# Start of the adaLN modulation phase: loading and transposing the small vectors, and the matmuls that form the first 2048 modulation columns

A Trainium2 kernel in Tile, reviewed for correctness before it was run.

## The reference

~~~python
import math
import jax, jax.numpy as jnp
from jax import lax
import numpy as np
D_MODEL = 1024
BATCH = 1
SEQ = 1024
DEPTH = 1
GRID_W = 64
CTX_LEN = 256
BLK = 128
WINDOW = 128
ROPE_BASE = 10000.0
EPS = 1e-6
NEG = -1e30
A_HEADS = 8
A_KV = 2
A_DH = 64
B_GROUPS = 4
B_DG = 64
B_CHUNK = 128
C_HEADS = 4
C_DQ = 32
C_DV = 64
D_MIX = A_HEADS * A_DH + B_GROUPS * B_DG + C_HEADS * C_DV
OFF_AQ = 0
OFF_AK = OFF_AQ + A_HEADS * A_DH
OFF_AV = OFF_AK + A_KV * A_DH
OFF_BU = OFF_AV + A_KV * A_DH
OFF_BV = OFF_BU + B_GROUPS * B_DG
OFF_CQ = OFF_BV + B_GROUPS * B_DG
OFF_CK = OFF_CQ + C_HEADS * 2 * C_DQ
OFF_CV = OFF_CK + C_HEADS * 2 * C_DQ
D_IN = OFF_CV + C_HEADS * C_DV
MOE_GROUPS = 4
MOE_PER_GROUP = 4
N_EXPERTS = MOE_GROUPS * MOE_PER_GROUP
MOE_TOPK = 2
D_EXPERT = 512
kernel_name = 'hybrid_parallel_group_dit_block'
def rmsnorm(x, g):
    xf = x.astype(jnp.float32)
    y = xf * lax.rsqrt(jnp.mean(xf * xf, axis=-1, keepdims=True) + EPS)
    return (y * g.astype(jnp.float32)).astype(x.dtype)
def axial_rope(x, rows, cols):
    dh = x.shape[-1]
    n = dh // 4
    inv = ROPE_BASE ** (-jnp.arange(n, dtype=jnp.float32) / n)
    xf = x.astype(jnp.float32)
    def rot(xp, pos):
        ang = pos[:, None] * inv
        cs = jnp.cos(ang)[None, :, None, :]
        sn = jnp.sin(ang)[None, :, None, :]
        x1, x2 = xp[..., :n], xp[..., n:]
        return jnp.concatenate([x1 * cs - x2 * sn, x1 * sn + x2 * cs], axis=-1)
    out = jnp.concatenate([rot(xf[..., :2 * n], rows), rot(xf[..., 2 * n:], cols)], axis=-1)
    return out.astype(x.dtype)
def _sink_probs(scores, sink):
    m = sink
    for s in scores:
        m = jnp.maximum(m, jnp.max(s, axis=-1, keepdims=True))
    es = [jnp.exp(s - m) for s in scores]
    den = jnp.exp(sink - m)
    for e in es:
        den = den + jnp.sum(e, axis=-1, keepdims=True)
    return [e / den for e in es]
def window_sink_attn(q, k, v, kc, vc, sink):
    Bn, S, Hq, dh = q.shape
    Hkv = k.shape[2]
    G = Hq // Hkv
    nb = S // BLK
    scale = dh ** -0.5
    qb = q.reshape(Bn, nb, BLK, Hkv, G, dh)
    def band(t):
        tp = jnp.pad(t, ((0, 0), (BLK, BLK), (0, 0), (0, 0))).reshape(Bn, nb + 2, BLK, Hkv, dh)
        return jnp.concatenate([tp[:, :-2], tp[:, 1:-1], tp[:, 2:]], axis=2)
    kb, vb = band(k), band(v)
    s_loc = jnp.einsum('bnqhgd,bnkhd->bnhgqk', qb, kb).astype(jnp.float32) * scale
    bi = jnp.arange(nb)[:, None, None]
    qpos = bi * BLK + jnp.arange(BLK)[None, :, None]
    kpos = (bi - 1) * BLK + jnp.arange(3 * BLK)[None, None, :]
    mask = (jnp.abs(kpos - qpos) <= WINDOW) & (kpos >= 0) & (kpos < S)
    s_loc = jnp.where(mask[None, :, None, None], s_loc, NEG)
    s_ctx = jnp.einsum('bnqhgd,bchd->bnhgqc', qb, kc).astype(jnp.float32) * scale
    p_loc, p_ctx = _sink_probs([s_loc, s_ctx], sink.astype(jnp.float32).reshape(Hkv, G, 1, 1))
    o = (jnp.einsum('bnhgqk,bnkhd->bnqhgd', p_loc.astype(v.dtype), vb)
         + jnp.einsum('bnhgqc,bchd->bnqhgd', p_ctx.astype(v.dtype), vc))
    return o.reshape(Bn, S, Hq * dh)
def ctx_sink_attn(qc, kc, vc, sink):
    Bn, L, Hq, dh = qc.shape
    Hkv = kc.shape[2]
    G = Hq // Hkv
    qg = qc.reshape(Bn, L, Hkv, G, dh)
    s = jnp.einsum('bqhgd,bkhd->bhgqk', qg, kc).astype(jnp.float32) * dh ** -0.5
    (p,) = _sink_probs([s], sink.astype(jnp.float32).reshape(Hkv, G, 1, 1))
    o = jnp.einsum('bhgqk,bkhd->bqhgd', p.astype(vc.dtype), vc)
    return o.reshape(Bn, L, Hq * dh)
def chunk_gmlp(u, v, ws, bs, gtok):
    Bn, L, _ = u.shape
    nc = L // B_CHUNK
    u = jax.nn.gelu(u).reshape(Bn, nc, B_CHUNK, B_GROUPS, B_DG)
    vf = jax.nn.gelu(v).astype(jnp.float32).reshape(Bn, nc, B_CHUNK, B_GROUPS, B_DG)
    mu = jnp.mean(vf, axis=-1, keepdims=True)
    var = jnp.mean(jnp.square(vf - mu), axis=-1, keepdims=True)
    vn = ((vf - mu) * lax.rsqrt(var + EPS) * gtok.astype(jnp.float32)).astype(u.dtype)
    s = jnp.einsum('gpq,bnqgd->bnpgd', ws, vn) + bs.T[:, :, None]
    return (u * s).reshape(Bn, L, B_GROUPS * B_DG)
def _diff_core(q1, q2, k1, k2, v, lam):
    scale = C_DQ ** -0.5
    p1 = jax.nn.softmax(jnp.einsum('bqhd,bkhd->bhqk', q1, k1).astype(jnp.float32) * scale, axis=-1)
    p2 = jax.nn.softmax(jnp.einsum('bqhd,bkhd->bhqk', q2, k2).astype(jnp.float32) * scale, axis=-1)
    w = p1 - lam * p2
    return jnp.einsum('bhqk,bkhe->bqhe', w.astype(v.dtype), v)
def diff_attn(q1, q2, k1, k2, v, lam):
    Bn, Lq, H, dq = q1.shape
    nb = Lq // BLK
    qb1 = q1.reshape(Bn, nb, BLK, H, dq).swapaxes(0, 1)
    qb2 = q2.reshape(Bn, nb, BLK, H, dq).swapaxes(0, 1)
    out = lax.map(lambda qs: _diff_core(qs[0], qs[1], k1, k2, v, lam), (qb1, qb2))
    return out.swapaxes(0, 1).reshape(Bn, Lq, H, v.shape[-1])
def diff_out(o, gsub, lam_init):
    Bn, L, H, dv = o.shape
    return (rmsnorm(o, gsub) * (1.0 - lam_init)).reshape(Bn, L, H * dv)
def token_mixers(h, hc, w_in, w_out, sink, ws, bs, gtok, gsub, lam, lam_init, rows, cols, ctx_out):
    Bn, S, _ = h.shape
    Lc = hc.shape[1]
    p = h @ w_in
    def heads(lo, hi, n, d):
        return p[..., lo:hi].reshape(Bn, S, n, d)
    def cproj(lo, hi, n, d):
        return (hc @ w_in[:, lo:hi]).reshape(Bn, Lc, n, d)
    qa = axial_rope(heads(OFF_AQ, OFF_AK, A_HEADS, A_DH), rows, cols)
    ka = axial_rope(heads(OFF_AK, OFF_AV, A_KV, A_DH), rows, cols)
    va = heads(OFF_AV, OFF_BU, A_KV, A_DH)
    ka_c = cproj(OFF_AK, OFF_AV, A_KV, A_DH)
    va_c = cproj(OFF_AV, OFF_BU, A_KV, A_DH)
    ya = window_sink_attn(qa, ka, va, ka_c, va_c, sink)
    yb = chunk_gmlp(p[..., OFF_BU:OFF_BV], p[..., OFF_BV:OFF_CQ], ws, bs, gtok)
    qd = axial_rope(heads(OFF_CQ, OFF_CK, 2 * C_HEADS, C_DQ), rows, cols).reshape(Bn, S, C_HEADS, 2, C_DQ)
    kd = axial_rope(heads(OFF_CK, OFF_CV, 2 * C_HEADS, C_DQ), rows, cols).reshape(Bn, S, C_HEADS, 2, C_DQ)
    vd = heads(OFF_CV, D_IN, C_HEADS, C_DV)
    kd_c = cproj(OFF_CK, OFF_CV, 2 * C_HEADS, C_DQ).reshape(Bn, Lc, C_HEADS, 2, C_DQ)
    vd_c = cproj(OFF_CV, D_IN, C_HEADS, C_DV)
    k1 = jnp.concatenate([kd_c[..., 0, :], kd[..., 0, :]], axis=1)
    k2 = jnp.concatenate([kd_c[..., 1, :], kd[..., 1, :]], axis=1)
    vall = jnp.concatenate([vd_c, vd], axis=1)
    yc = diff_out(diff_attn(qd[..., 0, :], qd[..., 1, :], k1, k2, vall, lam), gsub, lam_init)
    y = jnp.concatenate([ya, yb, yc], axis=-1) @ w_out
    if not ctx_out:
        return y, None
    ya_c = ctx_sink_attn(cproj(OFF_AQ, OFF_AK, A_HEADS, A_DH), ka_c, va_c, sink)
    yb_c = chunk_gmlp(hc @ w_in[:, OFF_BU:OFF_BV], hc @ w_in[:, OFF_BV:OFF_CQ], ws, bs, gtok)
    qd_c = cproj(OFF_CQ, OFF_CK, 2 * C_HEADS, C_DQ).reshape(Bn, Lc, C_HEADS, 2, C_DQ)
    yc_c = diff_out(diff_attn(qd_c[..., 0, :], qd_c[..., 1, :], kd_c[..., 0, :], kd_c[..., 1, :], vd_c, lam), gsub, lam_init)
    y_c = jnp.concatenate([ya_c, yb_c, yc_c], axis=-1) @ w_out
    return y, y_c
def hier_moe(h, w_rg, b_rg, w_re, b_re, w_gate, w_up, w_down):
    Bn, L, D = h.shape
    t = h.reshape(-1, D)
    pg = jax.nn.softmax((t @ w_rg).astype(jnp.float32) + b_rg.astype(jnp.float32), axis=-1)
    ptop, gsel = lax.top_k(pg, 1)
    le = ((t @ w_re).astype(jnp.float32) + b_re.astype(jnp.float32)).reshape(-1, MOE_GROUPS, MOE_PER_GROUP)
    le_g = jnp.sum(le * jax.nn.one_hot(gsel[:, 0], MOE_GROUPS, dtype=jnp.float32)[:, :, None], axis=1)
    lv, li = lax.top_k(le_g, MOE_TOPK)
    w = jax.nn.softmax(lv, axis=-1) * ptop
    eid = gsel * MOE_PER_GROUP + li
    gates = jnp.sum(jax.nn.one_hot(eid, N_EXPERTS, dtype=jnp.float32) * w[..., None], axis=1)
    y = jnp.zeros(t.shape, jnp.float32)
    for e in range(N_EXPERTS):
        he = jax.nn.silu(t @ w_gate[e]) * (t @ w_up[e])
        y = y + gates[:, e:e + 1] * (he @ w_down[e]).astype(jnp.float32)
    return y.astype(h.dtype).reshape(Bn, L, D)
def setup_inputs(seed: int = 0) -> dict:
    key = jax.random.key(seed)
    ks = jax.random.split(key, 32)
    def nrm(k, shape, s):
        return jax.random.normal(k, shape, jnp.float32) * s
    D = D_MODEL
    return {
        'x': nrm(ks[0], (BATCH, SEQ, D), 1.0),
        'c': nrm(ks[1], (BATCH, D), 1.0),
        'ctx': nrm(ks[2], (BATCH, CTX_LEN, D), 1.0),
        'c_ctx': nrm(ks[3], (D,), 1.0),
        'w_ada': nrm(ks[4], (DEPTH, D, 6 * D), 0.2 * D ** -0.5),
        'b_ada': nrm(ks[5], (DEPTH, 6 * D), 0.01),
        'g_mix': 1.0 + nrm(ks[6], (DEPTH, D), 0.01),
        'w_in': nrm(ks[7], (DEPTH, D, D_IN), D ** -0.5),
        'sink': nrm(ks[8], (DEPTH, A_HEADS), 0.5),
        'ws_tok': nrm(ks[9], (DEPTH, B_GROUPS, B_CHUNK, B_CHUNK), B_CHUNK ** -0.5),
        'bs_tok': 1.0 + nrm(ks[10], (DEPTH, B_GROUPS, B_CHUNK), 0.02),
        'g_tok': 1.0 + nrm(ks[11], (DEPTH, B_GROUPS, B_DG), 0.01),
        'lam_q1': nrm(ks[12], (DEPTH, C_DQ), 0.1),
        'lam_k1': nrm(ks[13], (DEPTH, C_DQ), 0.1),
        'lam_q2': nrm(ks[14], (DEPTH, C_DQ), 0.1),
        'lam_k2': nrm(ks[15], (DEPTH, C_DQ), 0.1),
        'g_sub': 1.0 + nrm(ks[16], (DEPTH, C_DV), 0.01),
        'w_out': nrm(ks[17], (DEPTH, D_MIX, D), D_MIX ** -0.5),
        'g_ffn': 1.0 + nrm(ks[18], (DEPTH, D), 0.01),
        'w_rg': nrm(ks[19], (DEPTH, D, MOE_GROUPS), D ** -0.5),
        'b_rg': nrm(ks[20], (DEPTH, MOE_GROUPS), 0.01),
        'w_re': nrm(ks[21], (DEPTH, D, N_EXPERTS), D ** -0.5),
        'b_re': nrm(ks[22], (DEPTH, N_EXPERTS), 0.01),
        'w_gate': nrm(ks[23], (DEPTH, N_EXPERTS, D, D_EXPERT), D ** -0.5),
        'w_up': nrm(ks[24], (DEPTH, N_EXPERTS, D, D_EXPERT), D ** -0.5),
        'w_down': nrm(ks[25], (DEPTH, N_EXPERTS, D_EXPERT, D), D_EXPERT ** -0.5),
        'g_final': 1.0 + nrm(ks[26], (D,), 0.01),
    }
def reference(x, c, ctx, c_ctx, w_ada, b_ada, g_mix, w_in, sink, ws_tok, bs_tok, g_tok,
              lam_q1, lam_k1, lam_q2, lam_k2, g_sub, w_out, g_ffn, w_rg, b_rg, w_re, b_re,
              w_gate, w_up, w_down, g_final):
    S = x.shape[1]
    ROWS = S // GRID_W
    rows = jnp.repeat(jnp.arange(ROWS, dtype=jnp.float32), GRID_W)
    cols = jnp.broadcast_to(jnp.arange(GRID_W, dtype=jnp.float32)[None, :], (ROWS, GRID_W)).reshape(-1)
    xc = ctx
    for l in range(DEPTH):
        last = l == DEPTH - 1
        mod = jax.nn.silu(c) @ w_ada[l] + b_ada[l]
        modc = jax.nn.silu(c_ctx) @ w_ada[l] + b_ada[l]
        sh1, sc1, gt1, sh2, sc2, gt2 = jnp.split(mod[:, None, :], 6, axis=-1)
        csh1, csc1, cgt1, csh2, csc2, cgt2 = jnp.split(modc[None, None, :], 6, axis=-1)
        lam_init = 0.8 - 0.6 * math.exp(-0.3 * l)
        lam = (jnp.exp(jnp.sum(lam_q1[l].astype(jnp.float32) * lam_k1[l].astype(jnp.float32)))
               - jnp.exp(jnp.sum(lam_q2[l].astype(jnp.float32) * lam_k2[l].astype(jnp.float32))) + lam_init)
        h = rmsnorm(x, g_mix[l]) * (1.0 + sc1) + sh1
        hc = rmsnorm(xc, g_mix[l]) * (1.0 + csc1) + csh1
        y, y_c = token_mixers(h, hc, w_in[l], w_out[l], sink[l], ws_tok[l], bs_tok[l], g_tok[l],
                              g_sub[l], lam, lam_init, rows, cols, not last)
        x = x + gt1 * y
        h2 = rmsnorm(x, g_ffn[l]) * (1.0 + sc2) + sh2
        x = x + gt2 * hier_moe(h2, w_rg[l], b_rg[l], w_re[l], b_re[l], w_gate[l], w_up[l], w_down[l])
        if not last:
            xc = xc + cgt1 * y_c
            hc2 = rmsnorm(xc, g_ffn[l]) * (1.0 + csc2) + csh2
            xc = xc + cgt2 * hier_moe(hc2, w_rg[l], b_rg[l], w_re[l], b_re[l], w_gate[l], w_up[l], w_down[l])
    return rmsnorm(x, g_final)
_drawn_inputs = setup_inputs
def setup_inputs(seed=0):
    import zlib
    import numpy as np
    out = dict(_drawn_inputs(seed))
    spreads = {}
    factors = {'ctx': 4.906,
     'c_ctx': 5.163,
     'b_ada': 6.364,
     'g_mix': 8.0,
     'sink': 8.0,
     'bs_tok': 8.0,
     'g_tok': 8.0,
     'lam_q1': 64.0,
     'lam_k1': 8.0,
     'lam_q2': 8.0,
     'lam_k2': 8.0,
     'g_sub': 8.0,
     'g_ffn': 8.0,
     'b_rg': 8.0,
     'b_re': 25.726,
     'g_final': 30.957}
    for name, (base, spread) in spreads.items():
        noise = np.random.default_rng([zlib.crc32(name.encode()), seed]).standard_normal(out[name].shape)
        drawn = base * np.exp(spread * noise) if base else spread * noise
        out[name] = __import__('jax').numpy.asarray(drawn.astype(out[name].dtype))
    for name, factor in factors.items():
        out[name] = (out[name] * factor).astype(out[name].dtype)
    return out
~~~

## The kernel before

This version passed the check below.

Parts that the change does not touch are left out, as marked.

~~~python
import math
from contextlib import ExitStack
import numpy as np
import concourse.bass as bass
import concourse.tile as tile
from concourse import mybir
from concourse._compat import with_exitstack
from concourse.masks import make_identity
F32 = mybir.dt.float32
F32R = mybir.dt.float32r
BF = mybir.dt.bfloat16
I32 = mybir.dt.int32
AF = mybir.ActivationFunctionType
OP = mybir.AluOpType
AX = mybir.AxisListType
PSUM = bass.MemoryType.PSUM
D = 1024
SEQ = 1024
CTX = 256
KD = D // 128
NT = SEQ // 128
NC_T = CTX // 128
EPS = 1e-6
KEYS = {}
SLOW, SLOWA = (2, 4, 6, 8, 10, 14, 16, 18, 20, 22, 24, 26, 28, 30), ((0, 4), (1, 1), (1, 2), (1, 3), (1, 4), (2, 2), (2, 3), (3, 1), (3, 3), (5, 0), (5, 1), (5, 2), (5, 3), (6, 0), (6, 2), (6, 3), (7, 1), (7, 3), (9, 1), (9, 2), (9, 3), (10, 0), (10, 2), (10, 3), (11, 2), (11, 4), (12, 2), (13, 2), (13, 3), (14, 1), (14, 2), (14, 4), (15, 0), (15, 4))
SHIFT = dict(weight=0.000291, ae=-858.79, af=-29721.2, ah=-37410, al=610.22, am=482.41, ap=1217.85, aph=-594.85,
             apl=-16920.8, at=2.44, c0=-335.75, cb=569.1, ce=-704.63, cj=-20453.7, cm=-991.15, cp=1.93, cs=-55994.2,
             ct=650.55, cv=-221, d1=-60016.7, d2=393.4, d3=-32485.4, f1=-851.48, f2=-14469.6, hn=1616.94,
             ho=-2941.09, k0e=-14433.7, k0h=-25612, k0l=-13650, k0t=-30113.2, kae=2968.94, kah=2398.94, kal=-17121.3,
# ... lines 30 to 39 left out
XG, AH = (24, 28), 5
FIN, FINF, LATE = 480, 4, 1
NW, NR, NF, NH = 19, 4, 4, 2
POOLED = (5, 15)
STRIDE = 1408
CAPS = [320, 192, 192, 192, 192, 192] + [128] * 7 + [64] * 3
AGAIN, LAGR = (0, 3, 4), 8.8
FIRST = 2
POOLED0, SLOWH = (6, 9, 10, 11, 13, 15, 18, 19), (3,)
CUT, EARLY, EARLY_SIZES = 6, 192, [128, 64]
ORDER = [0, 9, 13, 8, 3, 10, 4, 5, 1, 6, 14, 2, 7, 15, 12, 11]
DBG = []
STOP = None
class Plan:
    LAT = 0.04
    RESULT = dict(PE=0.17, ACT=0.11, DVE=0.08, POOL=0.04, SP=0.0)
    WINDOW, LITTLE, MUCH = 3.4133, 0.5, 0.92
    def __init__(self, rings):
        self.rings, self.steps, self.W, self.R, self.slot, self.taken, self.dma = rings, [], {}, {}, {}, {}, []
        self.port = []
    def add(self, engine, us, key, run, r=(), w=(), after=(), dma=None, port=False):
        i = len(self.steps)
        self.dma.append(dma if dma is None or isinstance(dma, tuple) else (dma, 1.2, 0.8))
# ... lines 63 to 69 left out
    def order(self):
        n, weight = len(self.steps), self.shift["weight"]
        rank = [weight * (s[2][0] + self.shift.get(s[2][1], 0.0)) for s in self.steps]
        deps, allocs, succ = [set() for _ in range(n)], [None] * n, [[] for _ in range(n)]
        for i, (_, _, _, _, r, w, after) in enumerate(self.steps):
            for v in r:
                deps[i].update(x for x in self.W.get(v, ()) if x != i)
# ... lines 77 to 91 left out
        def room(i):
            best, engine = None, self.steps[i][0]
            for s, v in enumerate(held[allocs[i][0]]):
                users = self.R.get(v, []) + self.W.get(v, [])
                if all(begin[x] is not None for x in users):
# ... lines 97 to 100 left out
        def roll():
            share = clock["busy"] / self.WINDOW
            if clock["full"] and share < self.LITTLE:
                clock["full"] = False
            elif not clock["full"] and share > self.MUCH:
                clock["full"] = True
# ... lines 107 to 121 left out
        while ready:
            best = None
            for i in ready:
# ... lines 125 to 128 left out
                if best is not None and t + rank[i] > best[0]:
                    continue
                s = None
                if allocs[i]:
                    rm = room(i)
                    if rm is None:
                        continue
                    t, s = max(t, rm[0]), rm[1]
                c = (t + rank[i], i, t, s)
# ... lines 138 to 171 left out
def block_kernel(ctx: ExitStack, tc: tile.TileContext, A, out):
    nc = tc.nc
    def dump(name, ap):
        if name in DBG:
            d = nc.dram_tensor("dbg_" + name, list(ap.shape), F32, kind="ExternalOutput").ap()
            nc.sync.dma_start(d, ap)
    consts = ctx.enter_context(tc.tile_pool(name="consts", bufs=1))
    dram = ctx.enter_context(tc.tile_pool(name="dram", bufs=1, space=bass.MemoryType.DRAM))
    ident = consts.tile([128, 128], F32)
    make_identity(nc, ident)
    table = dram.tile([16 * STRIDE, 2], F32)
    h2d = dram.tile([SEQ, D], F32)
    accd = dram.tile([SEQ, D], F32)
    mrow = dram.tile([4, D], F32)
    bud = dram.tile([128, NT, 256], F32)
    extrad = dram.tile([32, 2], I32)
    rc = ctx.enter_context(tc.tile_pool(name="rc", bufs=1))
    tokid = rc.tile([128, NT], I32)
    nc.gpsimd.iota(tokid, pattern=[[128, NT]], base=0, channel_multiplier=1)
    estep = rc.tile([128, 16], F32)
    nc.gpsimd.iota(estep, pattern=[[STRIDE, 16]], base=0, channel_multiplier=0, allow_small_or_imprecise_dtypes=True)
    w4 = rc.tile([128, 4], F32)
    nc.gpsimd.iota(w4, pattern=[[-1, 4]], base=4, channel_multiplier=0, allow_small_or_imprecise_dtypes=True)
    selsum = rc.tile([128, 16], F32)
    nc.vector.memset(selsum, 0.0)
    pA = ExitStack()
    projA = pA.enter_context(tc.tile_pool(name="projA", bufs=1))
    kv = projA.tile([128, 2560], F32, tag="kv", name="kv")
    ka = kv[:, 0:1280].rearrange("p (c n) -> p c n", c=10)
    va = kv[:, 1280:2560].rearrange("p (c n) -> p c n", c=10)
    bu = projA.tile([128, NT, 256], F32, tag="bu", name="bu")
    yc = projA.tile([128, NT, 256], F32, tag="yc", name="yc")
    shared = projA.tile([128, 4096], F32, tag="shared", name="hctx")
    pC = ExitStack()
    projC = pC.enter_context(tc.tile_pool(name="projC", bufs=1))
    kc = projC.tile([128, 4, 10, 64], F32)
    vc = [projC.tile([128, n, 256], F32, tag=t, name=t) for n, t in ((8, "vc"), (2, "vcB"))]
    qc = projC.tile([128, 4, NT, 64], F32, tag="qc", name="qc")
    bv = yc
    with ExitStack() as p1:
        hpool = p1.enter_context(tc.tile_pool(name="hpool", bufs=1))
        hH = hpool.tile([128, KD, SEQ], F32R)
        hL = hpool.tile([128, KD, SEQ], F32R)
        hc = shared.rearrange("p (a k t) -> p a k t", a=2, k=KD).bitcast(F32R)
        wraw = p1.enter_context(tc.tile_pool(name="wraw", bufs=6))
        wspl = p1.enter_context(tc.tile_pool(name="wspl", bufs=9))
        rope = p1.enter_context(tc.tile_pool(name="rope", bufs=1))
        work = p1.enter_context(tc.tile_pool(name="work1", bufs=2))
        psA = p1.enter_context(tc.tile_pool(name="psA", bufs=3, space=PSUM))
        def split_piece(w, slow=False):
            h = wspl.tile([128, 512], F32R, name="wh")
            l = wspl.tile([128, 512], F32R, name="wl")
# ... lines 224 to 229 left out
        early = (early * 2)[:32]
        def load_piece(c0, k, src="w_in"):
            w = early.pop(0) if early else wraw.tile([128, 512], F32, name="wr")
            nc.sync.dma_start(w, A[src][0, k * 128:(k + 1) * 128, c0:c0 + 512])
            return w
        def load_group(c0):
            return [split_piece(load_piece(c0, k)) for k in range(KD)]
        with ExitStack() as p0:
            stage = p0.enter_context(tc.tile_pool(name="stage", bufs=2))
            psT = p0.enter_context(tc.tile_pool(name="psT", bufs=2, space=PSUM))
            psM = p0.enter_context(tc.tile_pool(name="psM", bufs=2, space=PSUM))
            ahead = [load_piece(0, k, "w_ada") for k in range(AH)]
            rows = stage.tile([48, 128], F32, bufs=1)
            nc.sync.dma_start(rows[0:8], A["c"].rearrange("a (k p) -> (a k) p", p=128))
            nc.sync.dma_start(rows[8:16], A["c_ctx"].rearrange("(k p) -> k p", p=128))
            nc.sync.dma_start(rows[16:32], A["b_ada"][0:1, 0:2048].rearrange("a (k p) -> (a k) p", p=128))
            nc.sync.dma_start(rows[32:40], A["g_mix"].rearrange("a (k p) -> (a k) p", p=128))
            nc.sync.dma_start(rows[40:44], A["bs_tok"][0])
            nc.sync.dma_start(rows[44:48], A["bs_tok"][0])
            pr = psT.tile([128, 512], F32, name="pT")
            nc.tensor.transpose(pr[:, :48], rows, ident[:48, :48])
            cols = consts.tile([128, 48], F32)
            nc.vector.tensor_copy(cols, pr[:, :48])
            cs = consts.tile([128, 16], F32)
            nc.scalar.activation(cs, cols[:, 0:16], AF.Silu)
            cs2 = cs.rearrange("p (j k) -> p k j", j=2)
            csx = stage.tile([128, KD, 4], F32R, bufs=1)
            nc.vector.tensor_copy(csx[:, :, 0:2], cs2)
            nc.vector.tensor_sub(csx[:, :, 2:4], cs2, f32(csx[:, :, 0:2]))
            def load_x(tt):
                x = stage.tile([128, D], F32, name="x")
                src = A["ctx"][0, tt * 128:(tt + 1) * 128] if tt < 2 else A["x"][0, (tt - 2) * 128:(tt - 1) * 128]
                nc.sync.dma_start(x, src)
                junk = stage.tile([128, D], BF, name="junk", bufs=1)
                st = stage.tile([128, 4], F32, name="st", bufs=3)
                nc.scalar.activation(junk, x, AF.Square, accum_out=st[:, 0:1])
                nc.vector.tensor_scalar(st[:, 1:2], st[:, 0:1], 1.0 / D, EPS, op0=OP.mult, op1=OP.add)
                nc.scalar.activation(st[:, 2:3], st[:, 1:2], AF.Sqrt)
                nc.vector.reciprocal(st[:, 3:4], st[:, 2:3])
                nc.vector.tensor_scalar(x, x, st[:, 3:4], None, op0=OP.mult)
                return x
            pc = psA.tile([128, 512], F32, name="acc")
            mcol = consts.tile([128, 2, 16], F32)
            acol = consts.tile([128, 2, KD], F32)
            xs = {}
            def take_x(i):
                if i in XG:
                    xs[len(xs)] = load_x(len(xs))
            for g in range(4):
                pm = psM.tile([4, 512], F32, name="pm")
                for k in range(KD):
                    take_x(g * KD + k)
                    h, l = split_piece(ahead.pop(0) if ahead else load_piece(g * 512, k, "w_ada"))
                    turns = [(pm, csx[:, k, :], h), (pm[0:2], csx[:, k, 0:2], l)]
                    for i, (o, c, x) in enumerate(turns if k < KD - 1 else turns[::-1]):
                        nc.tensor.matmul(o, lhsT=c, rhs=x, start=(k + i == 0), stop=(k + i == KD))
                if g == 3:
                    raw_c = []
                    for k in range(KD):
                        take_x(4 * KD + k)
                        raw_c.append((load_piece(1536, k), k % 2 == 1))
                mr = stage.tile([4, 512], F32, name="mr", tag="hf", bufs=1)
                nc.vector.tensor_copy(mr, pm)
                for n in range(4):
                    nc.tensor.transpose(pc[:, g * 16 + n * 4:g * 16 + n * 4 + 4], mr[:, n * 128:(n + 1) * 128], ident[:4, :4])
                chunk = slice(g * 4, g * 4 + 4)
                parts = pc[:, g * 16:g * 16 + 16].rearrange("p (n i j) -> p i j n", i=2, j=2)
                nc.vector.tensor_tensor(mcol[:, :, chunk], parts[:, 0],
                                        cols[:, None, 16 + g * 4:20 + g * 4].to_broadcast([128, 2, 4]), op=OP.add)
                nc.vector.tensor_add(mcol[:, :, chunk], mcol[:, :, chunk], parts[:, 1])
                if g > 1:
                    kk = slice(g * 4 - 8, g * 4 - 4)
                    nc.vector.scalar_tensor_tensor(acol[:, :, kk], mcol[:, :, chunk], 1.0,
                                                   cols[:, None, 24 + g * 4:28 + g * 4].to_broadcast([128, 2, 4]),
                                                   op0=OP.add, op1=OP.mult)
            tab = rope.tile([128, NT, 192], F32)
            nc.vector.tensor_copy(tab[:, 0, 0:1], acol[:, 0, 0:1])
            nc.sync.dma_start(tab, A["rope"])
            for tt in range(10):
                x = xs[tt] if tt in xs else load_x(tt)
                j = 1 if tt < 2 else 0
                for half in range(2):
                    pt = psT.tile([128, 512], F32, name="pT")
                    for i in range(4):
                        k = half * 4 + i
                        nc.tensor.transpose(pt[:, i * 128:(i + 1) * 128], x[:, k * 128:(k + 1) * 128], ident)
                    hf = stage.tile([128, 4, 128], F32, name="hf", tag="hf", bufs=1)
                    for i in range(4):
# ... lines 318 to 320 left out
                    if tt + half == 0:
                        group_c = [split_piece(*w) for w in raw_c]
                    if tt < 2:
                        dh = hc[:, 0, half * 4:half * 4 + 4, tt * 128:(tt + 1) * 128]
# ... lines 325 to 331 left out
        def rotate(dst, p, t, dh, off):
# ... lines 333 to 336 left out
            t2 = work.tile([128, 512], F32, name="rt")[:, :heads * dh]
# ... lines 338 to 351 left out
        def project(tt, W, n0, n1):
            acc = psA.tile([128, 512], F32, name="acc")
            for k in range(KD):
                if tt < 2:
                    a, b = (hc[:, i, k, tt * 128:(tt + 1) * 128] for i in range(2))
                else:
                    a, b = (x[:, k, (tt - 2) * 128:(tt - 1) * 128] for x in (hH, hL))
                nc.tensor.matmul(acc[:, n0:n1], lhsT=a, rhs=W[k][0][:, n0:n1], start=(k == 0), stop=False)
                nc.tensor.matmul(acc[:, n0:n1], lhsT=a, rhs=W[k][1][:, n0:n1], start=False, stop=False)
                nc.tensor.matmul(acc[:, n0:n1], lhsT=b, rhs=W[k][0][:, n0:n1], start=False, stop=(k == KD - 1))
            return acc
        modp = p1.enter_context(tc.tile_pool(name="modp", bufs=2))
        psR = p1.enter_context(tc.tile_pool(name="psR", bufs=1, space=PSUM))
        ones_c = consts.tile([128, 1], F32R)
        nc.vector.tensor_scalar(ones_c, ident[:, 0:1], 0.0, 1.0, op0=OP.mult, op1=OP.add)
        fill = modp.tile([128, STRIDE // 8, 2], F32, name="sq2", tag="sq", bufs=1)
        nc.gpsimd.memset(fill, 0.0)
        nc.gpsimd.memset(fill.bitcast(I32)[:, :, 0], 4 * SEQ)
        nc.sync.dma_start(table.rearrange("(p j) c -> p j c", p=128), fill)
        def mod_row(j):
            c0 = 2048 + j * 512
            acc = psR.tile([128, 512], F32, name="macc", bufs=2)
            for k in range(KD):
                w = modp.tile([128, 512], F32, name="mw", bufs=3)
                nc.sync.dma_start(w, A["w_ada"][0, k * 128:(k + 1) * 128, c0:c0 + 512])
                if k == 0:
                    nc.vector.tensor_scalar(acc, w, cs[:, k:k + 1], None, op0=OP.mult)
                else:
                    nc.vector.scalar_tensor_tensor(acc, w, cs[:, k:k + 1], acc, op0=OP.mult, op1=OP.add)
            br = work.tile([1, 512], F32, name="br", tag="rt")
            nc.sync.dma_start(br, A["b_ada"][0:1, c0:c0 + 512])
            p = psR.tile([1, 512], F32, name="pr")
            h, l = (modp.tile([128, 512], F32R, name=n, bufs=1) for n in ("mh", "ml"))
            nc.scalar.activation(h, acc, AF.Copy)
            nc.vector.tensor_sub(l, acc, f32(h))
            nc.tensor.matmul(p, lhsT=ones_c, rhs=h, start=True, stop=False)
            nc.tensor.matmul(p, lhsT=ones_c, rhs=l, start=False, stop=True)
            nc.vector.tensor_add(br, br, p)
            if j // 2 == 2:
                gr = work.tile([1, 512], F32, name="gr", tag="rt")
# ... lines 392 to 394 left out
        gt = modp.tile([128, 256], F32, bufs=1)
        nc.sync.dma_start(gt, bcast_rows(A["g_tok"], 256))
        gst = modp.tile([128, 4, 32], F32, bufs=1)
        def gate_stats(t):
# ... lines 399 to 403 left out
            sq = modp.tile([128, 256], F32, name="sq", bufs=1)
            nc.scalar.activation(sq, bv[:, t, :], AF.Square)
            nc.vector.tensor_reduce(gst[:, 1, c], sq.rearrange("p (g d) -> p g d", g=4), axis=AX.X, op=OP.add)
        def gate():
            wsr = modp.tile([128, 4, 128], F32, name="mw", bufs=3)
            nc.sync.dma_start(wsr, A["ws_tok"][0].rearrange("g p q -> p g q"))
            wsT = modp.tile([128, 512], F32, name="wsT", tag="mw", bufs=3)
            pt = psR.tile([128, 512], F32, name="pr")
            for g in range(4):
                nc.tensor.transpose(pt[:, g * 128:(g + 1) * 128], wsr[:, g, :], ident)
            nc.vector.tensor_copy(wsT, pt)
            nc.vector.tensor_scalar(gst[:, 1, :], gst[:, 1, :], 1.0 / 64, EPS, op0=OP.mult, op1=OP.add)
# ... lines 416 to 420 left out
            for g in range(4):
                ps = psR.tile([128, 512], F32, name="pr")
                nc.tensor.matmul(ps, lhsT=wsT[:, g * 128:(g + 1) * 128], rhs=bv[:, :, g * 64:(g + 1) * 64],
                                 start=True, stop=True)
                nc.vector.scalar_tensor_tensor(bu[:, :, g * 64:(g + 1) * 64], ps.rearrange("p (t d) -> p t d", t=NT),
                                               cols[:, 40 + g:41 + g], bu[:, :, g * 64:(g + 1) * 64],
                                               op0=OP.add, op1=OP.mult)
        W = group_c
# ... lines 429 to 437 left out
        W = nxt
# ... lines 439 to 450 left out
        W = nxt
# ... lines 452 to 461 left out
        qa = projA.tile([128, 4096], F32, tag="shared", name="qa").rearrange("p (t n) -> p t n", t=NT)
        W = nxt
# ... lines 464 to 471 left out
    if "mrow" in DBG:
        d = nc.dram_tensor("dbg_mrow", [4, D], F32, kind="ExternalOutput").ap()
# ... lines 474 to 481 left out
    with ExitStack() as p2:
        one = p2.enter_context(tc.tile_pool(name="one2", bufs=1))
        work = p2.enter_context(tc.tile_pool(name="work2", bufs=2))
        psS = p2.enter_context(tc.tile_pool(name="psS", bufs=1, space=PSUM))
        lv = one.tile([128, 4, 32], F32)
        for i, n in enumerate(("lam_q1", "lam_k1", "lam_q2", "lam_k2")):
            nc.sync.dma_start(lv[:, i, :], bcast_rows(A[n], 32))
        lp = one.tile([128, 2, 32], F32)
        ls = one.tile([128, 4], F32)
# ... lines 491 to 494 left out
        mhalf = one.tile([128, 8], F32)
        nc.gpsimd.memset(mhalf, -0.5)
        nlam = one.tile([128, 1], F32)
# ... lines 498 to 500 left out
        gs = one.tile([128, 64], F32)
        nc.sync.dma_start(gs, bcast_rows(A["g_sub"], 64))
        nc.vector.tensor_scalar(gs, gs, 1.0 - lam_init, None, op0=OP.mult)
        nsink = one.tile([128, 8], F32)
        sink = one.tile([128, 8], F32)
        nc.sync.dma_start(sink, bcast_rows(A["sink"], 8))
        nc.vector.tensor_scalar(nsink, sink, -1.0, None, op0=OP.mult)
        identb = one.tile([128, 128], BF)
        nc.vector.tensor_copy(identb, ident)
        jp = one.tile([128, 128], I32)
        nc.gpsimd.iota(jp, pattern=[[1, 128]], base=0, channel_multiplier=-1)
        mprev = one.tile([128, 128], BF)
        mnext = one.tile([128, 128], BF)
        nc.vector.tensor_scalar(mprev, jp, 0.0, -1e30, op0=OP.is_lt, op1=OP.mult)
        nc.vector.tensor_scalar(mnext, jp, 0.0, -1e30, op0=OP.is_gt, op1=OP.mult)
        KA = one.tile([128, 2, 2, 1280], F32R)
        VS = one.tile([128, 10, 2, 128], F32R)
        va3 = va.rearrange("p c (k d) -> p c k d", k=2)
        rings = dict(SC=[psS.tile([128, 1536], F32, name="SC")], SA=[psS.tile([128, 1024], F32, name="SA")],
                     T=[psS.tile([128, 512], F32, name=f"T{i}") for i in range(3)])
        for name, n, width, dt in (("PT", 5, 512, F32), ("P0", 2, 1280, F32), ("P1", 2, 1280, F32), ("PH", 4, 512, F32R),
                                   ("PL", 4, 512, F32R), ("QC", 3, 512, F32R), ("QA", 3, 512, F32R), ("nat", 3, 512, F32R),
                                   ("natA", 2, 1024, F32R), ("KC", 2, 2560, F32R), ("PG", 1, 2560, F32)):
            rings[name] = [one.tile([128, width], dt, name=f"{name}{i}") for i in range(n)]
        rings["PG"].append(kv)
        spare = projA.tile([128, 2048], F32R, tag="bu", name="spare")
        for i, name in enumerate(("PH", "PL") * 2):
            rings[name].append(spare[:, i * 512:(i + 1) * 512])
        plan = Plan({name: len(x) for name, x in rings.items()})
# ... lines 530 to 532 left out
        def transposes(T, src, n):
            pt = buf(T)
            for i in range(n):
                nc.tensor.transpose(pt[:, i * 128:(i + 1) * 128], src(i), ident)
        def copy(engine, dst, src):
            if engine == "ACT":
# ... lines 539 to 550 left out
        def stack(v, src, dst_value, dst, key, engines, prio):
            eh, el, ee = engines
            T = ("T", v)
# ... lines 554 to 568 left out
        def query_piece(h, s, engines, prio):
            V = ("QC", h, s)
            def dst(engine, pt):
                copy(engine, buf(V), pt)
            stack(("nat", "q", h, s), qc[:, h, 2 * s:2 * s + 2, :], V, dst, False, engines, prio)
        scored, raws = [], {}
        K = dict(evC="ACT", evK="ACT", evQ="ACT")
        K.update(KEYS)
        GRP = ((0, 4), (4, 8), (8, 10))
        NU = 32
        def diff_unit(u, K):
# ... lines 580 to 585 left out
            def row_max(j):
                if j == 0:
                    small[0] = work.tile([128, 8], F32, name="st", bufs=8)
# ... lines 589 to 611 left out
            if u in SLOW:
                add("POOL", 1.42, (u, "cs"), scaled, r=[("rc", u)], w=[("P1", u)], port=True)
                add("POOL", 2.88, (u, "cj"), joined, r=[("P1", u)], w=[("P0", u)], port=True)
            else:
                add("DVE", 1.47, (u, "cb"), combine, r=[("rc", u), ("P1", u)], w=[("P0", u)], port=True)
            for g, (c0, c1) in enumerate(GRP):
                n = c1 - c0
                b = u + g * 0.2
                T, PT = ("T", u, g), ("PT", u, g)
# ... lines 621 to 624 left out
            O = ("T", "o", u)
            def mix():
                for g, (c0, c1) in enumerate(GRP):
                    for c in range(c0, c1):
                        nc.tensor.matmul(buf(O)[:, 0:64], lhsT=buf(("PT", u, g))[:, (c - c0) * 128:(c - c0 + 1) * 128],
# ... lines 630 to 633 left out
        def head_norm(h, u):
# ... lines 635 to 643 left out
            def sums():
                s = z["s"] = work.tile([128, 8], F32, name="hn")
# ... lines 646 to 654 left out
            add(e, us, prio, lambda: eng.tensor_tensor(y, y, gs[:, None, :].to_broadcast([128, NT, 64]), op=OP.mult),
                w=[("hy", h)], port=True)
        ahead = {}
        def key_piece_a(q, prio):
            v = ("natA", "k", q)
# ... lines 660 to 662 left out
            add("ACT", 0.52, (prio, "kah"), lambda: copy("ACT", view(0), src), r=["kv"], w=[v])
            ahead[0] = add("DVE", 0.6, (prio, "kal"), lambda: sub("DVE", view(1), src, f32(view(0))), r=["kv"], w=[v], port=True)
            for c in range(2):
                T = ("T", "ka", q, c)
# ... lines 667 to 674 left out
        def window_tile(t, K):
# ... lines 676 to 679 left out
            b = 4 * t
            add("POOL", 0.68, (b, "qah"), lambda: copy("POOL", view(0), src), w=[v], after=[ahead[max(t - 1, 0)]], port=True)
            add("POOL", 1.25, (b, "qal"), lambda: sub("POOL", view(1), src, f32(view(0))), w=[v], port=True)
            for kv_ in range(2):
                window_group(t, kv_, K)
        def window_group(t, kv_, K):
# ... lines 686 to 695 left out
            TQ, Q = ("T", "qa", g), ("QA", g)
# ... lines 697 to 700 left out
            def scores(i):
# ... lines 702 to 704 left out
                L = S[:, 512:512 + nl]
                for x in range(2):
                    nc.tensor.matmul(L, lhsT=q, rhs=KA[:, kv_, x, 256 + b0 * 128:256 + b1 * 128], start=(x == 0), stop=False,
                                     skip_group_check=True)
                if b0 < t:
                    nc.tensor.matmul(L[:, 0:128], lhsT=identb, rhs=mprev, start=False, stop=True, skip_group_check=True)
                if b1 > t + 1:
                    nc.tensor.matmul(L[:, nl - 128:nl], lhsT=identb, rhs=mnext, start=False, stop=True, skip_group_check=True)
            def row_max(i):
                if i == 0:
                    z["st"] = work.tile([128, 6, 4], F32, name="ast", bufs=3)
# ... lines 716 to 723 left out
            for i in range(4):
                k = b + i * 0.5
                ahead[t] = add("PE", 0.79, (k, "sc"), lambda i=i: scores(i), r=[Q] + [("KA", q) for q in needs], w=[("SA", g, i)])
                add("DVE", 0.31 + 1.04e-3 * n, (k, "am"), lambda i=i: row_max(i), r=[("SA", g, i)], w=[("nm", g, i)])
                add("ACT", 0.23 + 0.84e-3 * n, (k, "ae"), lambda i=i: exp(i), r=[("SA", g, i), ("nm", g, i)],
# ... lines 729 to 745 left out
            for c in range(last + 1):
                k = b + c * 0.3
                T, H, L = ("T", "a", g, c), ("PH", g, c), ("PL", g, c)
# ... lines 749 to 751 left out
                if (g, c) in SLOWA:
                    F = ("PT", "a", g, c)
# ... lines 754 to 759 left out
            O = ("T", "oa", g)
            def mix():
                turns = [(0, 0)] + [(1, c) for c in range(last + 1)] + [(0, c) for c in range(1, last + 1)]
                for x, c in turns:
                    kt = c if c < 2 else 2 + b0 + c - 2
                    nc.tensor.matmul(buf(O)[0:128 - 64 * x], lhsT=VS[:, kt, kv_, 64 * x:128], rhs=buf((("PH", "PL")[x], g, c)),
# ... lines 766 to 770 left out
            def cross():
                o = out4()
                tmp = z["tmp"] = work.tile([128, 2, 128], F32, name="otmp", bufs=1)
# ... lines 774 to 805 left out
        for i in range(9):
            def piece(i=i):
                n, k = divmod(i, KD)
                dst = flat["kc"][:, i * 512:(i + 1) * 512] if i < 5 else flat["qc"][:, (i - 5) * 512:(i - 4) * 512]
                nc.sync.dma_start(dst, A["w_out"][0, k * 128:(k + 1) * 128, n * 512:(n + 1) * 512])
            last = max(x for h in range(4) if h == i - 5 or 640 * h < i * 512 + 512 <= 2560 for x in raws["kq"[i > 4], h])
            add("SP", 0.5, (32, "wo"), piece, after=[last])
        with tc.manual_schedule():
            plan.emit()
# ... lines 815 to 822 left out
    WHY = "computed on the chip within these bounds"
    SP, POOL = mybir.EngineType.SP, mybir.EngineType.Pool
    with ExitStack() as p4:
        one = p4.enter_context(tc.tile_pool(name="one4", bufs=1, reuse_waits="tile"))
        work = p4.enter_context(tc.tile_pool(name="work4", bufs=2, reuse_waits="tile"))
        psF = p4.enter_context(tc.tile_pool(name="psF", bufs=1, space=PSUM))
# ... lines 829 to 833 left out
        def tiles(name, width, n, dt=F32, pool=one):
            return [pool.tile([128, width], dt, name=f"{name}{i}") for i in range(n)]
        rings = dict(IX=tiles("IX", 2, 24), F=tiles("F", 1024, NF) + cut("kc", 1024, 2))
        WX = tiles("WX", 1024, NW - 16, F32R)
        rings.update(
            R=tiles("R", 512, NR) + over(projC, "vcB", 512, 1, 512, dt=F32) + cut("kv", 512, 1, 2048) +
            cut("kc", 512, 1, 2048), C=tiles("C", 1024, 1) + cut("kv", 1024, 2), XP=tiles("XP", 2048, 2, F32R), he=tiles("he", 512, NH),
            W=tiles("W", 1024, 16, F32R) + WX + over(projC, "vc", 1024, 2, 2048) + over(projA, "bu", 1024, 2, 2048) + over(projC, "qc", 1024, 2, 2048) +
            over(projA, "shared", 1024, 4, 4096) + over(projA, "yc", 1024, 2, 2048),
            A=tiles("A", 512, 6, pool=psF), T=tiles("T", 512, 2, pool=psF))
# ... lines 844 to 853 left out
        def place(b):
# ... lines 855 to 857 left out
            if tag not in late:
                late[tag] = pool.tile([128, total], dt, tag=tag, name="late_" + tag)
# ... lines 860 to 873 left out
        wr = one.tile([128, KD, 20], F32)
        rb = one.tile([128, 20], F32)
        jp = one.tile([128, 128], I32)
        tri = one.tile([128, 128], BF)
        ones = one.tile([128, 128], BF)
# ... lines 879 to 892 left out
        def slab(value, key, src, r=(), engine="DVE"):
            R = ("R",) + value
# ... lines 895 to 897 left out
        def three(acc, ah, al, w, first, last):
            nc.tensor.matmul(acc, lhsT=ah, rhs=w[:, 0:512], start=first, stop=False)
            nc.tensor.matmul(acc, lhsT=ah, rhs=w[:, 512:1024], start=False, stop=False)
            nc.tensor.matmul(acc, lhsT=al, rhs=w[:, 0:512], start=False, stop=last)
        def turn(T, src, n, rows=128):
            for i in range(n):
                nc.tensor.transpose(buf(T)[:, i * rows:(i + 1) * rows], src(i), ident[:rows, :rows])
        for i in range(16):
            n, k = divmod(i, KD)
            v = ("W", "wo", n, k)
            if i < 9:
# ... lines 909 to 916 left out
        lgs = one.tile([128, NT, 20], F32)
        gap_ = one.tile([128, 2], F32)
        cnt = one.tile([128, 16], F32)
        ie = one.tile([128, 16], F32)
        q16 = one.tile([128, 16, 16], F32)
        q2 = one.tile([128, 16, 16], F32)
        order = one.tile([128, 16], F32)
        scnt = one.tile([128, 16], F32)
        def small(shape, name, dt=F32, bufs=2):
            return work.tile(shape, dt, name=name, bufs=bufs)
# ... lines 927 to 934 left out
        mhalf = one.tile([128, 1], F32)
        nc.gpsimd.memset(mhalf, -0.5)
        eps_ = one.tile([128, 1], F32)
# ... lines 938 to 940 left out
        def out_tile(t):
            b = TILE * t
            X, Y, YB, TY, Hn, HT = ("F", "x", t), ("XP", "y", t), ("he", "yb", t), ("T", "y", t), ("F", "h", t), ("F", "hT", t)
            z = {}
            rows = slice(t * 128, t * 128 + 128)
            load(1.39, (b - 14, "x"), lambda: buf(X), lambda: A["x"][0, t * 128:(t + 1) * 128], [X],
                 after=[chain["h2", t - 2]] if t > 1 else [])
# ... lines 948 to 960 left out
            for n in range(2):
                acc = ("A", "o", t, n)
                for k in range(KD):
                    add("PE", 0.684, (b + 5.2 * n + 0.65 * k, "o"), lambda n=n, k=k, acc=acc: three(
                        buf(acc), buf(Y)[:, k * 128:(k + 1) * 128], buf(Y)[:, 1024 + k * 128:1024 + (k + 1) * 128],
                        buf(("W", "wo", n, k)), k == 0, k == KD - 1), r=[Y, ("W", "wo", n, k)], w=[acc])
                c = slice(n * 512, n * 512 + 512)
                k = b + 5.2 * n + 5.2
# ... lines 969 to 977 left out
            k = b + 12
            add("SP", 0.45, (k, "ox"), lambda: nc.sync.dma_start(accd[rows], buf(X)), r=[X, ("x1", t, 0), ("x1", t, 1)], w=[("acc", t)], dma=1.39)
            def inverse():
                nc.gpsimd.tensor_add(z["st"][:, 2:3], z["st"][:, 0:1], z["st"][:, 1:2])
# ... lines 982 to 987 left out
            add(es, us, (k, "oi"), lambda eng_s=eng_s: eng_s.tensor_add(buf(Hn), buf(Hn), const("sh2")), r=[("C", "sh2")], w=[Hn], port=True)
            chain["h2", t] = add("SP", 0.45, (k, "ox"), lambda: nc.sync.dma_start(h2d[rows], buf(Hn)), r=[Hn], w=[("h2d", t)], dma=1.39)
            H2 = Hn
            if t in AGAIN:
                H2 = ("F", "h2", t)
                k += LAGR
                load(1.39, (k, "hr"), lambda: buf(H2), lambda: h2d[rows], [H2], r=[("h2d", t)],
                     after=[chain["lg", t - 1]] if t else [])
            for a in range(2):
                T = ("T", "h", t, a)
# ... lines 998 to 1001 left out
            LG, PP = ("A", "lg", t), ("A", "pp", t)
            def logits():
                for k in range(KD):
                    nc.tensor.matmul(buf(LG)[:, :20], lhsT=buf(HT)[:, k * 128:(k + 1) * 128], rhs=wr[:, k, :], start=(k == 0),
                                     stop=(k == KD - 1))
            chain["lg", t] = add("PE", 1.72, (k, "ol"), logits, r=[HT], w=[LG])
            lg = lgs[:, t, :]
# ... lines 1009 to 1038 left out
            def places():
                nc.tensor.matmul(buf(PP)[:, :16], lhsT=tri, rhs=z["sel"][:, 0, :], start=True, stop=False)
                nc.tensor.matmul(buf(PP)[:, :16], lhsT=ones, rhs=z["sel"][:, 1, :], start=False, stop=True)
            def gates():
                wt, g4 = z["wt"], z["g4"]
# ... lines 1044 to 1079 left out
        oi = rc.tile([128, 16], I32)
        oi0 = rc.tile([128, 1], I32)
        lead = one.tile([128, 16], F32)
# ... lines 1083 to 1125 left out
        nxi = rc.tile([128, 1], I32)
        NB2 = ("A", "cnt", 1)
        caps = one.tile([128, 16], F32)
        for r, c in enumerate(CAPS):
            nc.gpsimd.memset(caps[:, r:r + 1], float(c))
        i11 = one.tile([128, 11], F32)
        nc.gpsimd.iota(i11, pattern=[[128, 11]], base=0, channel_multiplier=0, allow_small_or_imprecise_dtypes=True)
        i32f = one.tile([128, 32], F32)
        nc.gpsimd.iota(i32f, pattern=[[1, 32]], base=0, channel_multiplier=0, allow_small_or_imprecise_dtypes=True)
        exi = rc.tile([128, 32, 2], I32)
        EXT = ("F", "ext")
        cum = one.tile([128, 17], F32)
        nbl = one.tile([128, 16], F32)
        ex = one.tile([128, 3, 32], F32)
# ... lines 1140 to 1184 left out
        E_ = {}
# ... lines 1186 to 1198 left out
        SKIP = dict(bounds_check=SEQ - 1, oob_is_err=False)
        class Block:
            def __init__(self, m):
                self.m = m
            def index(self, slot, ix):
                self.ix = ix[:self.m]
                self.off = bass.IndirectOffsetOnAxis(ap=self.ix.bitcast(I32)[:, 0:1], axis=0)
                nc.sync.dma_start(self.ix, table[bass.ds(slot, self.m), :])
            def gather(self, dst, src, rows=SEQ):
                nc.gpsimd.indirect_dma_start(out=dst[:self.m], out_offset=None, in_=src[0:rows, :], in_offset=self.off, **SKIP)
            def scatter(self, dst, src, **kw):
                nc.gpsimd.indirect_dma_start(out=dst, out_offset=self.off, in_=src[:self.m], in_offset=None, **SKIP, **kw)
# ... lines 1211 to 1216 left out
            def turn(self, T, src, c0, n):
                for i in range(n):
                    nc.tensor.transpose(T[:, i * self.m:(i + 1) * self.m], src[:self.m, (c0 + i) * 128:(c0 + i + 1) * 128],
                                        ident[:self.m, :self.m])
            def parts(self, store, n):
                m = self.m
# ... lines 1223 to 1231 left out
            def product(self, store, n, k, acc, w, first, last):
# ... lines 1233 to 1239 left out
                def rest():
                    nc.tensor.matmul(acc[0:64], lhsT=v[:, 0:64], rhs=w[k][:, 512:1024], start=False, stop=False)
                for f in ((rest, main) if last else (main, rest)):
                    f()
# ... lines 1244 to 1247 left out
            def silu(self, he, acc):
                nc.scalar.activation(he[:self.m], acc[:self.m], AF.Silu)
            def times_up(self, he, acc):
                nc.vector.scalar_tensor_tensor(he[:self.m], acc[:self.m], self.ix[:, 1:2], he[:self.m], op0=OP.mult, op1=OP.mult)
# ... lines 1252 to 1258 left out
        def expert_block(j, r, m, slot, early, late, key, kd):
            B = Block(m)
            half = m == 64
            XG, XP, HP, HE, YE = ("F", "xg", j), ("XP", "x", j), ("W", "hp", j), ("he", "h", j), ("F", "ye", j)
# ... lines 1263 to 1269 left out
            for a in range(8 // nt):
                T = ("T", "x", j, a)
# ... lines 1272 to 1275 left out
            us = 0.456 if half else 0.684
            for x, name in enumerate("gu"):
                acc, TMP = ("A", name, j), (HE if x == 0 else ("he", "u", j))
                for i in range(8):
# ... lines 1280 to 1291 left out
            T = ("T", "h", j)
# ... lines 1293 to 1314 left out
            XA, ST, J = ("F", "xa", j), ("st", j), ("he", "fj", "e", j)
# ... lines 1316 to 1329 left out
        def final_tile(t, key):
# ... lines 1331 to 1334 left out
            J, ST = ("he", "fj", t), ("bst", t)
# ... lines 1336 to 1356 left out
        SLABS = [("g", i) for i in range(8)] + [("u", i) for i in range(8)] + [("d", i) for i in range(8)]
# ... lines 1358 to 1386 left out
        def extra_block(e, slot):
            B = Block(128)
            R, W, F = rings["R"], rings["W"], rings["F"]
            XP, HE, g2, T = rings["XP"][0], rings["he"][0], const("gt2"), rings["T"]
            own = [place(w) for w in W]
            HP, XA = own[24], F[2]
# ... lines 1393 to 1430 left out
_INS = ['x', 'c', 'ctx', 'c_ctx', 'w_ada', 'b_ada', 'g_mix', 'w_in', 'sink', 'ws_tok', 'bs_tok', 'g_tok',
# ... lines 1432 to 1445 left out
def kernel(**inputs):
# ... lines 1447 to 1452 left out
    for n, a in given.items():
        arrays[f"in_{n}_dram"] = a
        args[n] = nc.dram_tensor(f"in_{n}_dram", a.shape, mybir.dt.from_np(a.dtype), kind="ExternalInput").ap()
    out = nc.dram_tensor("out_0_dram", (1, SEQ, D), F32, kind="ExternalOutput").ap()
# ... lines 1457 to 1461 left out
~~~

## The change

The change shortens the path to the first modulation matmul. Only `c` and `c_ctx` are loaded at the start, on the ACT queue, and SiLU reads their transpose straight from PSUM. The bias, `g_mix` and `bs_tok` rows follow in `other_rows()` during the first column group. Two of every eight weight pieces skip the high/low split and go through a plain fp32 matmul against an fp32 copy of the activations, `csf`, which relieves the engines that do the splitting.

~~~diff
--- before.py
+++ after.py
@@ -238,25 +238,32 @@
             stage = p0.enter_context(tc.tile_pool(name="stage", bufs=2))
             psT = p0.enter_context(tc.tile_pool(name="psT", bufs=2, space=PSUM))
             psM = p0.enter_context(tc.tile_pool(name="psM", bufs=2, space=PSUM))
             ahead = [load_piece(0, k, "w_ada") for k in range(AH)]
-            rows = stage.tile([48, 128], F32, bufs=1)
-            nc.sync.dma_start(rows[0:8], A["c"].rearrange("a (k p) -> (a k) p", p=128))
-            nc.sync.dma_start(rows[8:16], A["c_ctx"].rearrange("(k p) -> k p", p=128))
-            nc.sync.dma_start(rows[16:32], A["b_ada"][0:1, 0:2048].rearrange("a (k p) -> (a k) p", p=128))
-            nc.sync.dma_start(rows[32:40], A["g_mix"].rearrange("a (k p) -> (a k) p", p=128))
-            nc.sync.dma_start(rows[40:44], A["bs_tok"][0])
-            nc.sync.dma_start(rows[44:48], A["bs_tok"][0])
+            cols = consts.tile([128, 48], F32)
+            cs = consts.tile([128, 16], F32)
+            rows = stage.tile([16, 128], F32, bufs=1)
+            nc.scalar.dma_start(rows[0:8], A["c"].rearrange("a (k p) -> (a k) p", p=128))
+            nc.scalar.dma_start(rows[8:16], A["c_ctx"].rearrange("(k p) -> k p", p=128))
             pr = psT.tile([128, 512], F32, name="pT")
-            nc.tensor.transpose(pr[:, :48], rows, ident[:48, :48])
-            cols = consts.tile([128, 48], F32)
-            nc.vector.tensor_copy(cols, pr[:, :48])
-            cs = consts.tile([128, 16], F32)
-            nc.scalar.activation(cs, cols[:, 0:16], AF.Silu)
+            nc.tensor.transpose(pr[:, :16], rows, ident[:16, :16])
+            nc.scalar.activation(cs, pr[:, 0:16], AF.Silu)
             cs2 = cs.rearrange("p (j k) -> p k j", j=2)
             csx = stage.tile([128, KD, 4], F32R, bufs=1)
             nc.vector.tensor_copy(csx[:, :, 0:2], cs2)
             nc.vector.tensor_sub(csx[:, :, 2:4], cs2, f32(csx[:, :, 0:2]))
+            csf = stage.tile([128, KD, 4], F32, bufs=1)
+            nc.gpsimd.memset(csf, 0.0)
+            nc.vector.tensor_copy(csf[:, :, 0:2], cs2)
+            def other_rows():
+                more = stage.tile([32, 128], F32, bufs=1)
+                nc.sync.dma_start(more[0:16], A["b_ada"][0:1, 0:2048].rearrange("a (k p) -> (a k) p", p=128))
+                nc.sync.dma_start(more[16:24], A["g_mix"].rearrange("a (k p) -> (a k) p", p=128))
+                nc.sync.dma_start(more[24:28], A["bs_tok"][0])
+                nc.sync.dma_start(more[28:32], A["bs_tok"][0])
+                pr = psT.tile([128, 512], F32, name="pT")
+                nc.tensor.transpose(pr[:, :32], more, ident[:32, :32])
+                nc.vector.tensor_copy(cols[:, 16:48], pr[:, :32])
             def load_x(tt):
                 x = stage.tile([128, D], F32, name="x")
                 src = A["ctx"][0, tt * 128:(tt + 1) * 128] if tt < 2 else A["x"][0, (tt - 2) * 128:(tt - 1) * 128]
                 nc.sync.dma_start(x, src)
@@ -278,12 +285,17 @@
             for g in range(4):
                 pm = psM.tile([4, 512], F32, name="pm")
                 for k in range(KD):
                     take_x(g * KD + k)
-                    h, l = split_piece(ahead.pop(0) if ahead else load_piece(g * 512, k, "w_ada"))
-                    turns = [(pm, csx[:, k, :], h), (pm[0:2], csx[:, k, 0:2], l)]
-                    for i, (o, c, x) in enumerate(turns if k < KD - 1 else turns[::-1]):
-                        nc.tensor.matmul(o, lhsT=c, rhs=x, start=(k + i == 0), stop=(k + i == KD))
+                    if (g, k) == (0, 6):
+                        other_rows()
+                    piece = ahead.pop(0) if ahead else load_piece(g * 512, k, "w_ada")
+                    if k % 4 == 3:
+                        nc.tensor.matmul(pm, lhsT=csf[:, k, :], rhs=piece, start=False, stop=(k == KD - 1))
+                        continue
+                    h, l = split_piece(piece)
+                    nc.tensor.matmul(pm, lhsT=csx[:, k, :], rhs=h, start=(k == 0), stop=False)
+                    nc.tensor.matmul(pm[0:2], lhsT=csx[:, k, 0:2], rhs=l, start=False, stop=False)
                 if g == 3:
                     raw_c = []
                     for k in range(KD):
                         take_x(4 * KD + k)
~~~

## The check

The check is the build for the chip, then a run in the instruction-level simulator with its race detector on. The run must end, and the outputs must be finite and agree with the reference within bounds. The ways it can end:

A. it passes
B. a data race: two accesses to the same memory (SBUF, PSUM or DRAM) that nothing orders, a PSUM bank conflict among them
C. a semaphore race: a wait that different increments can meet, or an increment or clear that is not ordered with a wait and can change what the wait sees
D. deadlock or hang: instructions wait on each other for ever, whether the build finds the cycle, the simulator stops, or the run times out
E. NaN or inf turns up in an output or on the way
F. wrong values: finite, but they differ from the reference by more than the check allows
G. a read of memory that was never written or still holds another tile's data, or an access out of bounds
H. the build refuses the kernel: no space, an operand or instruction that the hardware rules do not allow, or a check of the builder such as low-precision accumulation
I. the chip stops the program with an error

## The review, before the run

**Layout of `cols`.** The old transpose filled 48 columns: `c` 0–7, `c_ctx` 8–15, `b_ada` 16–31, `g_mix` 32–39, `bs_tok` 40–47. The new `more` holds `b_ada` in rows 0–15, `g_mix` in 16–23 and `bs_tok` in 24–31. They land through `cols[:, 16:48]` at the same columns as before.

Columns 0–15 are now never written. Their only visible reader was the old SiLU, which now reads `pr[:, 0:16]`. The remaining visible reads start at `16 + g * 4`, `24 + g * 4` (with g ≥ 2) and `40 + g`, so all are at 16 or above. Safe.

**Order of `other_rows()`.** It is traced at `(g, k) == (0, 6)`. The first read of `cols` comes after the k loop of g = 0. Program order therefore puts the write before the read, and Tile adds the wait.

**PSUM slots.** `psT` has two slots for `pT`. The first `pr` is freed by SiLU and the second by the copy into `cols`; neither waits on a later tile. Banks are psA 3 + psT 2 + psM 2 = 7 of 8. The extra transpose falls inside an open `pm` group but writes a different bank, so its clear cannot touch `pm`'s bits.

**Accumulation group of `pm`.**
- The only `start=True` is at k = 0, on all four rows.
- The low matmul writes `pm[0:2]` inside that region, as before.
- k = 3 and k = 7 write all four rows with `start=False`, and k = 7 carries the only `stop=True`.
- The old reversal of `turns` is not needed, since the last matmul already covers all of `pm`.
- F32R and F32 now mix in one group. Each matmul has operands of one kind, and PSUM accumulates in fp32. The window scores already mix F32R with bf16 in one group.

**Algebra.** For the split pieces, rows 0–1 get `ch·wh + ch·wl` and rows 2–3 get `cl·wh`. For k = 3 and 7, rows 0–1 get the full fp32 product. Rows 2–3 get zero, because `csf` is cleared by `memset` and only columns 0–1 are overwritten. The later sum `parts[:, 0] + parts[:, 1]` still gives the full product. Precision is no worse, and the routing logits already rely on fp32 matmuls.

**`csf` ordering.** The Pool memset, DVE copy and PE read act on one tracked tile. The columns `2:4` are initialised.

**Weight buffers.** For k % 4 == 3 the reader of `piece` is now PE instead of the splitters. Reuse of an `early` slice or later writes to its host tile must wait for that matmul. `piece` is an ordinary view, so the dependency is recorded. `load_piece` fills it by an SP DMA from fp32 DRAM, and the Trainium skill's page "DMA: Bandwidth & Descriptors" reserves casting DMAs for GpSimd, so it is F32 and matches `csf`. `wspl` rotates through 24 pairs instead of 32, with no new holder.

**DMA issue.** `nc.scalar.dma_start` is the other HWDGE engine. The two writes cover `rows[0:8]` and `rows[8:16]`, and the transpose reads exactly those 16 rows.

**SBUF space: the place deserving least trust.** `rows` still costs 512 B per partition; `more` adds 512 and `csf` 128.
- Stage: 512 + 128 + 8192 + 2048 + 96 + 2048 + 640 = 13,664 B.
- Under it: projA 43,008, projC 28,672, hpool 65,536, wraw 12,288, wspl 36,864, rope 6,144, work1 about 4,096, consts and rc about 1,570; about 198,180 in all.
- The sum is about 211,840 B, against about 212,800 usable (about 208 KiB). About 1 KiB is left.

Hidden lines could hold further tiles. However, the passing version already fitted `modp` at 13,184 B or more on the same base, and the attention phase counts to about 212,500 B. A further double-buffered 2 KiB work tag would have overflowed before the change, so the addition should fit.

**Deadlock.** The new DMAs on SP wait on nothing produced later. The matmuls wait on `cs`, which needs only the first two DMAs and one transpose.

Chances: A 88%, B 1%, C 0.5%, D 1.5%, E 0.5%, F 2.5%, G 1.5%, H 4%, I 0.5%.

Forecast: A

## The result

The version passed the check. It also gave the right result on a Trainium2 chip.

## An earlier try

An earlier version of this change read memory that it had not written, or went out of bounds:

~~~text
RuntimeError: Attempt to read data for sbuf tensor cols_130 (id: 21) accessed memory that's uninitialized
~~~

From that version to this one:

~~~diff
--- before.py
+++ after.py
@@ -280,19 +280,19 @@
             acol = consts.tile([128, 2, KD], F32)
             xs = {}
             def take_x(i):
                 if i in XG:
                     xs[len(xs)] = load_x(len(xs))
             for g in range(4):
                 pm = psM.tile([4, 512], F32, name="pm")
                 for k in range(KD):
                     take_x(g * KD + k)
-                    if (g, k) == (1, 0):
+                    if (g, k) == (0, 6):
                         other_rows()
                     piece = ahead.pop(0) if ahead else load_piece(g * 512, k, "w_ada")
                     if k % 4 == 3:
                         nc.tensor.matmul(pm, lhsT=csf[:, k, :], rhs=piece, start=False, stop=(k == KD - 1))
                         continue
                     h, l = split_piece(piece)
                     nc.tensor.matmul(pm, lhsT=csx[:, k, :], rhs=h, start=(k == 0), stop=False)
                     nc.tensor.matmul(pm[0:2], lhsT=csx[:, k, 0:2], rhs=l, start=False, stop=False)
                 if g == 3:
~~~

## Which parts matter

Each of these was run through the same check:

- the change without its part at lines 242 to 254 (from `rows = stage.tile([48, 128], F32, bufs=1)`) of the kernel before: passed the check
- the change without its part at lines 282 to 285 (from `h, l = split_piece(ahead.pop(0) if ahead else load_piece(g * 512, k, "`) of the kernel before: was refused by the build ("  line 1464, in kernel: with tile.TileContext(nc, schedule_with_timeline_sim=True) as tc:")

## Why

**The place of `other_rows()`.** This decides whether the change holds.
- The tail of each `g` trip runs after its eight `k` trips. It reads `cols[:, None, 16 + g * 4:20 + g * 4]`, which for `g == 0` is columns 16 to 19.
- After the change, their only printed writer is `nc.vector.tensor_copy(cols[:, 16:48], pr[:, :32])`.
- With `(g, k) == (0, 6)` that copy is issued two `k` trips before the first tail. Tile records a read after a write and orders the two.

The earlier try differed only in the condition `(1, 0)`. That trip comes after the whole of trip `g == 0`, its tail included, so the tail read columns 16 to 19 before any code had written them. The run stopped with `Attempt to read data for sbuf tensor cols_130 (id: 21) accessed memory that's uninitialized`. The message names the tensor and not the instruction. The count of trips and the one-line fix point to that tail.

No wait could have helped. Tile takes its order from the order in which the code issues accesses, so a writer issued later is not a producer for that read.

**The two sides of the split load.** Without the part at lines 242 to 254, the old 48-row load stays. `cols` is then filled once by it and again by `other_rows()` with the same values. That passed, so the shorter front load is not what makes the version correct.

Without the part at lines 282 to 285, the build refused the kernel. In that mix nothing calls `other_rows()`, so `cols` has no writer in the printed code, while later code still reads it. Tile gives a slot at the first write, so this is the likely cause. The tool line shows only the `with tile.TileContext(...)` statement, not the reason.

**The accumulation group in `pm`.**
- `start=(k == 0)` stands only in the split branch, and k = 0 takes that branch because 0 % 4 is not 3. It writes all four rows.
- `stop=(k == KD - 1)` stands in the plain branch, and k = 7 takes that branch and also writes all four rows.

Had the plain pieces been chosen by `k % 4 == 0`, with the flags left as they are, no matmul would have carried `start`. By the Trainium skill's page "PSUM — Partial Sum Buffer", such a group adds to whatever lies where the bits are set. Not run.

**The sum of the halves.** A plain piece puts the whole product in rows 0 and 1 and zero in rows 2 and 3. The zeros come from `nc.gpsimd.memset(csf, 0.0)`, issued before the copy into `csf[:, :, 0:2]`. Adding `parts[:, 1]` to `parts[:, 0]` then counts nothing twice. Leaving out the memset would feed unwritten columns 2 and 3 to the matmul; swapping the two lines would wipe the activations. Neither was run.

**Front load and buffers.** SiLU reads `pr[:, 0:16]`, which the 16-row transpose writes. `more` and `rows` are each filled in full before their transposes. A plain `piece` is read by the PE directly, and reuse of its buffer waits on that matmul.

**Not settled.** No run gives the spare SBUF, the numerical margin or the time gained.

## On a chip

The version also gave the right result on a Trainium2 chip, so for that run the mixed F32R and F32 group in `pm` and the ACT-queue loads are borne out. Whether the kernel became faster stays open; nothing shown measures it.

## The review in hindsight

The review forecast A, and the decisive step was sound: "The first read of `cols` comes after the k loop of g = 0. Program order therefore puts the write before the read". The earlier try, with the call at `(1, 0)`, failed on exactly that read.

It also checked that columns 0 to 15 of `cols` have no visible reader left, and that the `start` and `stop` flags sit on k = 0 and k = 7. Both follow from the code and fit the pass.

Its emphasis was no fault. It named SBUF space as the place deserving least trust, since hidden lines could hold further tiles. The place of `other_rows()` could be settled from the printed code, though it too leaves little room: the last trip at which the call can stand before the first tail is `(0, 7)`, one later than the trip chosen. The space estimate was careful and the build did accept the kernel, but no run shows the figure of about 1 KiB left.

## What to carry to other kernels

When a load moves from a prologue into a loop, find the first reader of every column it fills, the tail of the first trip included, and check that the call stands before it in code order. Tile takes dependencies from the order in which the code issues accesses, so a first writer placed after its reader leaves an uninitialized read. When some trips of an accumulation loop take a new branch, check by trip number that the first matmul still carries `start` and that the last carries `stop` over the whole output.
